# A change to a kernel

A Trainium2 kernel in raw Bass for eight cores. Each change is traced through the code before it is run; then its result is given, and at the end why.

## The inputs

From the reference program:

~~~python
D_MODEL = 2048
BATCH = 1
SEQ = 8192
DEPTH = 1
MIX_WIDTH = D_MODEL
ATTN_WIDTH = MIX_WIDTH // 2
GMLP_WIDTH = MIX_WIDTH - ATTN_WIDTH
N_DIFF_HEADS = 8
DIFF_HEAD_DIM = ATTN_WIDTH // (2 * N_DIFF_HEADS)
DIFF_V_DIM = 2 * DIFF_HEAD_DIM
N_GMLP_GROUPS = 8
GMLP_GROUP_DIM = GMLP_WIDTH // N_GMLP_GROUPS
CHUNK = 128
Q_BLOCK = 128
ROPE_THETA = 10000.0
D_FF = -(-8 * D_MODEL // (3 * 256)) * 256
RMS_EPS = 1e-6
LN_EPS = 1e-5
SUBLN_EPS = 1e-5
Q_WIDTH = 2 * N_DIFF_HEADS * DIFF_HEAD_DIM
K_WIDTH = Q_WIDTH
V_WIDTH = N_DIFF_HEADS * DIFF_V_DIM
IN_PROJ_WIDTH = Q_WIDTH + K_WIDTH + V_WIDTH + 2 * GMLP_WIDTH
def setup_inputs(seed: int = 0) -> dict:
    key = jax.random.key(seed)
    ks = jax.random.split(key, 20)
    f32 = jnp.float32
    nrm = lambda k, shape, s: jax.random.normal(k, shape, f32) * s
    gain = lambda k, shape: 1.0 + 0.01 * jax.random.normal(k, shape, f32)
    x = jax.random.normal(ks[0], (BATCH, SEQ, D_MODEL), f32)
    offset = jax.random.randint(ks[1], (BATCH, 1), 0, 1024, dtype=jnp.int32)
    positions = jnp.arange(SEQ, dtype=jnp.int32)[None, :] + offset
    return {
        "x": x,
        "positions": positions,
        "pre_mix_g": gain(ks[2], (DEPTH, D_MODEL)),
        "w_in": nrm(ks[3], (DEPTH, D_MODEL, IN_PROJ_WIDTH), D_MODEL ** -0.5),
        "lambda_q1": nrm(ks[4], (DEPTH, DIFF_HEAD_DIM), 0.1),
        "lambda_k1": nrm(ks[5], (DEPTH, DIFF_HEAD_DIM), 0.1),
        "lambda_q2": nrm(ks[6], (DEPTH, DIFF_HEAD_DIM), 0.1),
        "lambda_k2": nrm(ks[7], (DEPTH, DIFF_HEAD_DIM), 0.1),
        "subln_g": gain(ks[8], (DEPTH, DIFF_V_DIM)),
        "gmlp_ln_g": gain(ks[9], (DEPTH, GMLP_WIDTH)),
        "gmlp_ln_b": nrm(ks[10], (DEPTH, GMLP_WIDTH), 0.01),
        "w_s": nrm(ks[11], (DEPTH, N_GMLP_GROUPS, CHUNK, CHUNK), CHUNK ** -0.5),
        "b_s": nrm(ks[12], (DEPTH, N_GMLP_GROUPS, CHUNK), 0.01),
        "w_out": nrm(ks[13], (DEPTH, MIX_WIDTH, D_MODEL), MIX_WIDTH ** -0.5),
        "post_mix_g": gain(ks[14], (DEPTH, D_MODEL)),
        "pre_ffn_g": gain(ks[15], (DEPTH, D_MODEL)),
        "w_gate": nrm(ks[16], (DEPTH, D_MODEL, D_FF), D_MODEL ** -0.5),
        "w_up": nrm(ks[17], (DEPTH, D_MODEL, D_FF), D_MODEL ** -0.5),
        "w_down": nrm(ks[18], (DEPTH, D_FF, D_MODEL), D_FF ** -0.5),
        "post_ffn_g": gain(ks[19], (DEPTH, D_MODEL)),
    }
~~~

## The kernel

This version passes the check below. Parts that the changes do not touch are left out, as marked.

~~~python
import math
import numpy as np
import ml_dtypes
from contextlib import ExitStack
import concourse.bass as bass
import concourse.mybir as mybir
from concourse.bass_utils import run_bass_kernel_spmd
F32 = mybir.dt.float32
BF16 = mybir.dt.bfloat16
I32 = mybir.dt.int32
AF = mybir.ActivationFunctionType
ALU = mybir.AluOpType
AX = mybir.AxisListType
NCORES = 8
S = 8192
D = 2048
TOK = S // NCORES
NT = TOK // 128
NTA = S // 128
KC = D // 128
CW = 512
NCH = S // CW
DFF = 5632
NG = DFF // 512
INW = 5120
LAMBDA_INIT = 0.8 - 0.6 * math.exp(-0.3 * 0)
RMS_EPS = 1e-6
LN_EPS = 1e-5
SUBLN_EPS = 1e-5
PI = math.pi
SC = 1.0 - 2e-6
C1 = 6.28125
C2 = 2 * PI - C1
ROUND = 12582912.0
NW = 2 * NCH
LAST = NW - 1
SB0 = 16512
KB = 1024
class Chain:
    def __init__(self, eng, sem):
        self.eng = eng
        self.sem = sem
        self.n = 0
    def __call__(self, ins):
        ins.then_inc(self.sem, 1)
        self.n += 1
        self.eng.wait_ge(self.sem, self.n)
def build_nc():
    nc = bass.Bass("TRN2", target_bir_lowering=False)
    dt = nc.dram_tensor
    def din(name, shape, dtype=F32):
        return dt(name, shape, dtype, kind="ExternalInput").ap()
# ... lines 53 to 76 left out
    r_scr = dt("r_scr", [NCH, CW], F32).ap()
# ... lines 78 to 80 left out
    sem = lambda name: es.enter_context(nc.semaphore(name))
# ... lines 82 to 93 left out
    Vp = [at("Vpa", 124.5, [128, 4, 4, 132], BF16), at("Vpb", 128.625, [128, 4, 4, 132], BF16)]
# ... lines 95 to 98 left out
    rb = [at("rba", 180.75, [128, CW], F32), at("rbb", 182.75, [128, CW], F32)]
    rt = [at("rt%d" % i, 184.75 + 2 * i, [128, CW], F32) for i in range(4)]
# ... lines 101 to 127 left out
    NGU = 5
# ... lines 129 to 138 left out
    ps = es.enter_context(nc.psum_tensor("ps", [128, 8, 512], F32))
# ... lines 140 to 144 left out
    halfpi_set = sem("halfpi_set")
    ones_set = sem("ones_set")
    lam_sums = sem("lam_sums")
    lam_exps = sem("lam_exps")
# ... lines 149 to 152 left out
    ang_ready = sem("ang_ready")
    tab_ready = sem("tab_ready")
    tab_out = [sem("tab_out0"), sem("tab_out1")]
    tb_in = [sem("tb_in0"), sem("tb_in1")]
    tab_scaled = sem("tab_scaled")
    xtok_in = [sem("xtok_in0"), sem("xtok_in1")]
    xrow_in = [sem("xrow_in0"), sem("xrow_in1")]
    x_ssq = sem("x_ssq")
    r_var = sem("r_var")
    r_ln = sem("r_ln")
    r_ready = sem("r_ready")
    r_stored = sem("r_stored")
    rb_in = sem("rb_in")
    x0_in = [sem("x0_in%d" % i) for i in range(4)]
    xT_in = [sem("xT_in0"), sem("xT_in1")]
    wq_in = [sem("wq_in%d" % i) for i in range(4)]
    wq_scaled = sem("wq_scaled")
    q_mm = sem("q_mm")
    q_read = sem("q_read")
    q_rot = sem("q_rot")
    q_out = [sem("q_out0"), sem("q_out1")]
    gm_in = [sem("gm_in%d" % i) for i in range(4)]
    gm_scaled = [sem("gm_scaled%d" % i) for i in range(4)]
    pj_mm = sem("pj_mm")
    gv_gelu = sem("gv_gelu")
# ... lines 178 to 183 left out
    gate_mm = sem("gate_mm")
    gate_read = sem("gate_read")
    u_mul = sem("u_mul")
    u_gelu = sem("u_gelu")
    u_done = sem("u_done")
    cat_out = sem("cat_out")
    cat_in = sem("cat_in")
    wk_in = [sem("wk_in%d" % i) for i in range(4)]
    wv_in = [sem("wv_in0"), sem("wv_in1")]
    wk_scaled = sem("wk_scaled")
    wv_scaled = sem("wv_scaled")
    kv_mm = sem("kv_mm")
    kv_read = sem("kv_read")
    k_rot = sem("k_rot")
    k_in = [sem("k_in0"), sem("k_in1")]
    sc_mm = sem("sc_mm")
    exp_done = sem("exp_done")
    av_mm = sem("av_mm")
    oacc_ev = sem("oacc_ev")
    o_var = sem("o_var")
    o_ln = sem("o_ln")
    o_rs_set = sem("o_rs_set")
    head_done = sem("head_done")
    c_tr = sem("c_tr")
    c_evA = sem("c_evA")
# ... lines 209 to 217 left out
    m_std = sem("m_std")
    x1_ready = sem("x1_ready")
    x1_out = [sem("x1_out0"), sem("x1_out1")]
    n_ssq = sem("n_ssq")
    n_var = sem("n_var")
    n_std = sem("n_std")
    d_hb = sem("d_hb")
    d_tr = sem("d_tr")
    d_evA = sem("d_evA")
# ... lines 227 to 243 left out
    def psbf(b):
        return ps[:, b, :].bitcast(BF16)
    def smc(i, n=1):
        return sm[:, i:i + n]
    def row_bcast(d):
        return d.partition_broadcast(128).rearrange("p o f -> p (o f)")
    lt = sm[:, 0:64]
# ... lines 251 to 258 left out
    U_TILES = [(4 * ci + f, tc) for ci in range(2) for tc in range(2) for f in range(4)]
    HEADS_AT = [(15, 4), (15, 5), (15, 6), (15, 7), (16, 0), (16, 1), (16, 3), (16, 5)]
    def kv_bank(j, u):
        return 4 + u % 4 if j == 0 else 7
    UNITS = [(0, c, f, tc) for tc in range(2) for c in range(2) for f in range(2)]
    UNITS += [(g, c, f, tc) for g in range(1, NG) for c in range(2) for f in range(2) for tc in range(2)]
    def last_use(p):
        g, c = p // 4, p // 2 % 2
        return 8 * g + (4 * c + 4 if g else 2 * c + 6)
    @block.sync
    def _(e):
        def load_pos(i):
            for g in range(4):
                c = 4 * i + g
                e.dma_start(out=posi[i][32 * g:32 * g + 32, :],
                            in_=pos_d[:, c * CW:(c + 1) * CW].partition_broadcast(32).rearrange("p o f -> p (o f)")
                            ).then_inc(pos_in[i], 16)
        def store_tables(i):
            e.wait_ge(tab_ready, i + 1)
            for s in range(2):
                e.dma_start(out=tab_scr[s, 128 * i:128 * i + 128, :], in_=tabst[i % 2][:, s, :]).then_inc(tab_out[i % 2], 16)
        def load_tables(q):
            c = q % NCH
            for g in range(4):
                e.dma_start(out=tb[q % 2][32 * g:32 * g + 32, :, :],
                            in_=tab_scr[:, 32 * c:32 * c + 32, :].rearrange("s f t -> f s t")).then_inc(tb_in[q % 2], 16)
        def store_r(c):
            e.wait_ge(r_ready, c + 1)
            e.dma_start(out=r_scr[c].rearrange("(t p) -> p t", p=128), in_=r[:, 4 * c:4 * c + 4],
                        allow_slow_non_contiguous=True).then_inc(r_stored, 16)
            e.wait_ge(r_stored, 16 * (c + 1))
        def broadcast_r(q):
            e.dma_start(out=rb[q % 2], in_=row_bcast(r_scr[q % NCH:q % NCH + 1, :])).then_inc(rb_in, 16)
        def shuffle_queries(n):
            c, g = n // 4, n % 4
            e.wait_ge(q_rot, n + 1)
            for m in range(4):
                for half in range(2):
                    row = (m % 2) * 64 + half * 32
                    e.dma_start(out=qT[row:row + 32, 2 * g + m // 2, c * CW:(c + 1) * CW],
                                in_=kst[n % 2][32 * m:32 * m + 32, half, :]).then_inc(q_out[n % 2], 16)
        def shuffle_keys(j, g):
            e.wait_ge(k_rot, 2 * j + g + 1)
            for m in range(4):
                for half in range(2):
                    row = (m % 2) * 64 + half * 32
                    e.dma_start(out=Kc[j % 2][row:row + 32, 2 * g + m // 2, :],
                                in_=kst[g][32 * m:32 * m + 32, half, :]).then_inc(k_in[g], 16)
        e.dma_start(out=g1c, in_=g1c_d).then_inc(g1c_in, 16)
        e.dma_start(out=invf, in_=invf_d).then_inc(invf_in, 16)
        load_pos(0)
        e.dma_start(out=lamb[:], in_=row_bcast(lam_d)).then_inc(consts_in, 16)
        e.dma_start(out=gscb, in_=row_bcast(subg_d)).then_inc(consts_in, 16)
        e.dma_start(out=identb[:], in_=ident_d).then_inc(consts_in, 16)
        for i in range(1, 4):
# ... lines 314 to 331 left out
        e.wait_ge(tab_ready, 4)
        e.dma_start(out=lnG[:], in_=row_bcast(lng_d)).then_inc(gmlp_in, 16)
        e.dma_start(out=lnB[:], in_=row_bcast(lnb_d)).then_inc(gmlp_in, 16)
        e.dma_start(out=bsb[:], in_=row_bcast(bs_d)).then_inc(gmlp_in, 16)
        store_r(2)
        e.wait_ge(u_done, 16)
        e.dma_start(out=cat_scr, in_=catT).then_inc(cat_out, 16)
        shuffle_keys(0, 0)
        shuffle_keys(0, 1)
        for j in range(LAST):
            q = j + 2
            if q < NW:
                e.wait_ge(k_rot, 2 * (q - 1))
                load_tables(q)
                if 2 < q < NCH:
                    store_r(q)
                e.wait_ge(tab_scaled, q - 1)
                broadcast_r(q)
            if j == 16:
                e.wait_ge(x_ssq, NTA)
                e.dma_start(out=catT, in_=cat_scr).then_inc(cat_in, 16)
            shuffle_keys(j + 1, 0)
            shuffle_keys(j + 1, 1)
        e.wait_ge(kv_read, 8 * NW)
        e.wait_ge(k_rot, 2 * NW)
        for g in range(2):
            e.wait_ge(k_in[g], 128 * NW)
        e.dma_start(out=g2b, in_=row_bcast(g2_d)).then_inc(g2_in, 16)
        e.dma_start(out=g3b, in_=row_bcast(g3_d)).then_inc(g3_in, 16)
        for t in range(NT):
            if t >= 1:
                e.wait_ge(x1_ready, t)
                e.dma_start(out=x1_scr[(t - 1) * 128:t * 128, :], in_=mx[(t - 1) % 2]).then_inc(x1_out[(t - 1) % 2], 16)
            e.dma_start(out=xres, in_=xall_d[t * 128:(t + 1) * 128, :]).then_inc(xr_in, 16)
        e.wait_ge(x1_ready, NT)
        e.dma_start(out=x1_scr[(NT - 1) * 128:NT * 128, :], in_=mx[(NT - 1) % 2]).then_inc(x1_out[(NT - 1) % 2], 16)
        e.wait_ge(d_hb, NT)
        e.dma_start(out=g4b, in_=row_bcast(g4_d)).then_inc(g4_in, 16)
        for t in range(NT):
            if t == 0:
                e.wait_ge(u_mm, 8 * NG)
                for b in range(2):
                    e.wait_ge(x1_out[b], 64)
            if t >= NGU:
                e.wait_ge(y_ready, t - NGU + 1)
# ... lines 377 to 383 left out
    def _(e):
# ... lines 385 to 407 left out
        for b in range(2):
            e.memset(Vp[b][:, :, :, 128:132], 1.0).then_inc(ones_set, 1)
        e.wait_ge(pj_mm, 24)
        e.dma_start(out=wv, in_=wv_d[0]).then_inc(wv_in[0], 16)
        def load_xtok(T):
            e.wait_ge(x_ssq, T - 1)
            e.dma_start(out=xtok[T % 2], in_=xall_d[T * 128:(T + 1) * 128, :]).then_inc(xrow_in[T % 2], 16)
        def load_chunk(q):
            e.wait_ge(kv_mm, 8 * (q - 1))
            e.dma_start(out=xT[q % 2][:], in_=xT_d[q % NCH]).then_inc(xT_in[q % 2], 16)
        e.wait_ge(cat_out, 16)
        for j in range(LAST):
            c = j + 3
            if c < NCH:
                load_xtok(4 * c)
                load_xtok(4 * c + 1)
            if j == 15:
                e.wait_ge(kv_mm, 8 * NCH)
                e.dma_start(out=wv, in_=wv_d[1]).then_inc(wv_in[1], 16)
            if j + 2 < NW:
                load_chunk(j + 2)
            if c < NCH:
                load_xtok(4 * c + 2)
                load_xtok(4 * c + 3)
            if j == 14:
                e.wait_ge(kv_mm, 8 * NCH - 4)
                for g in range(2):
                    e.dma_start(out=wk[:, g, :, :], in_=wk_d[2 + g]).then_inc(wk_in[2 + g], 16)
        for n, done in enumerate((8 * LAST, 8 * LAST + 4, 8 * NW, 8 * NW)):
            e.wait_ge(kv_mm, done)
            e.dma_start(out=wob[n], in_=wout_d[n]).then_inc(wo_in[n], 16)
        def load_piece(p):
            e.dma_start(out=gub[p % NGU], in_=wgu_d[p]).then_inc(gu_in[p % NGU], 16)
        def load_down(g):
            for hf in range(2):
                e.dma_start(out=wdb[g % 2][hf], in_=wd_d[2 * g + hf]).then_inc(wd_in[g % 2], 16)
        e.wait_ge(c_tr, NT)
        load_piece(0)
        load_piece(1)
        e.wait_ge(d_mm, 32)
        load_piece(2)
        load_piece(3)
        e.wait_ge(d_tr, 2 * NT)
        load_piece(4)
        e.wait_ge(d_hb, NT)
        for b in range(2):
            e.wait_ge(x1_out[b], 64)
        load_down(0)
        e.wait_ge(x1_ready, NT)
        load_down(1)
        for p in range(NGU, 4 * NG):
            e.wait_ge(u_mm if (p - NGU) % 2 else g_mm, last_use(p - NGU))
            load_piece(p)
            if p % 4 == 3 and 3 <= p // 4 <= NG - 1:
                e.wait_ge(dn_mm, 32 * (p // 4 - 2))
                load_down(p // 4 - 1)
        e.wait_ge(dn_mm, 32 * (NG - 2))
        load_down(NG - 1)
    @block.tensor
    def _(e):
        def transpose_half(rows, half, bank):
            pb = psbf(bank)
            for i in range(8):
                k = half * 8 + i
                ins = e.transpose(pb[:, i * 128:(i + 1) * 128], rows[:, k * 128:(k + 1) * 128], identb[:])
            return ins
        for n in range(8):
# ... lines 475 to 481 left out
            for ab in range(2):
                for k in range(KC):
                    if n == 0 and ab == 0 and k % 4 == 0:
                        e.wait_ge(x0_in[k // 4], 16)
                    ins = e.matmul(ps[:, 2 * (n % 4) + ab, :], wq[:, g, k, ab * 128:(ab + 1) * 128], xT[c][:, k, :],
                                   start=k == 0, stop=k == KC - 1)
            ins.then_inc(q_mm, 1)
        def gate_matmul(t):
            e.wait_ge(vln_ready, t + 1)
            if t >= 2:
                e.wait_ge(gate_read, t - 1)
            else:
                e.wait_ge(q_read, 7 + t)
            b = 4 + 2 * (t % 2)
            vl = vlnb[t % 2]
            for g in range(8):
                ins = e.matmul(ps[:, b + g // 4, (g % 4) * 128:(g % 4 + 1) * 128], vl[:, g * 128:(g + 1) * 128],
                               wsT[:, g * 128:(g + 1) * 128], start=True, stop=True)
            ins.then_inc(gate_mm, 1)
        for hf in range(2):
# ... lines 502 to 504 left out
            for t in range(NT):
                v = 8 * hf + t
                if v < 4:
                    e.wait_ge(q_read, 5 + v // 2)
                else:
                    e.wait_ge(gv_gelu, v - 3)
                for k in range(KC):
# ... lines 512 to 516 left out
        for i, (fc, tc) in enumerate(U_TILES):
            if i % 8 == 0:
                e.wait_ge(gm_scaled[i // 8], 1)
            if i < 4:
                e.wait_ge(gv_gelu, 13 + i)
            else:
                e.wait_ge(u_mul, i - 3)
            for k in range(KC):
                ins = e.matmul(ps[:, i % 4, :], gm[fc // 4][:, k, (fc % 4) * 128:(fc % 4 + 1) * 128],
                               xT[tc][:, k, :], start=k == 0, stop=k == KC - 1)
            ins.then_inc(pj_mm, 1)
            if i < 4:
                gate_matmul(4 + i)
        def kv_half(j, u, half):
            n = 8 * j + u
            X, bank = xT[j % 2], kv_bank(j, u)
            if half == 0:
                if j == 0:
                    if u < 4:
                        e.wait_ge(gate_read, NT)
                    else:
                        e.wait_ge(kv_read, n - 3)
                else:
                    e.wait_ge(kv_read, n)
                if u == 0 and j >= 2:
                    e.wait_ge(xT_in[j % 2], 16 * (j // 2 + j % 2))
                if j % NCH == 0 and u in (0, 2):
                    e.wait_ge(wk_scaled, 2 * (j // NCH) + u // 2 + 1)
            if j % NCH == 0 and u == 4:
                e.wait_ge(wv_scaled, 4 * (j // NCH) + 2 * half + 2)
            for k in range(8 * half, 8 * half + 8):
                if u < 4:
                    ins = e.matmul(ps[:, bank, :], wk[:, u // 2, k, (u % 2) * 128:(u % 2 + 1) * 128], X[:, k, :],
                                   start=k == 0, stop=k == KC - 1)
                else:
                    ins = e.matmul(ps[:, bank, :], X[:, k, (u - 4) * 128:(u - 3) * 128], wv[:, k, :],
                                   start=k == 0, stop=k == KC - 1)
            if half == 1:
                ins.then_inc(kv_mm, 1)
        def scores(s):
            j, h, qc, e2 = s // 16, s % 16 // 4, s % 4 // 2, s % 2
            head = 4 * (j // NCH) + h
            if s % 16 in (0, 8):
                e.wait_ge(k_in[s % 16 // 8], 128 * (j + 1))
            qs = slice(qc * 512, (qc + 1) * 512)
            for i in range(2):
                if s >= 1:
                    e.wait_ge(exp_done, 2 * s - 1 + i)
                ksl = slice((2 * e2 + i) * 128, (2 * e2 + i + 1) * 128)
                e.matmul(ps[:, 2 * i, :], Kc[j % 2][0:64, h, ksl], qT[0:64, head, qs], start=True, stop=True)
                e.matmul(ps[:, 2 * i + 1, :], Kc[j % 2][64:128, h, ksl], qT[64:128, head, qs],
                         start=True, stop=True).then_inc(sc_mm, 1)
        def values(n, part):
            j, h = n // 8, n % 8 // 2
            e.wait_ge(exp_done, 4 * n + 4)
            if part == 0 and n >= 1:
                e.wait_ge(oacc_ev, n)
            if n % 8 == 0 and part == 0:
                e.wait_ge(kv_read, 8 * j + 8)
            for m in range(4 * part, 4 * part + 4):
                for kt in range(4):
                    ins = e.matmul(ps[:, 4 + m // 3, (m % 3) * 130:(m % 3) * 130 + 129], Eb[n % 2][:, kt, m * 128:(m + 1) * 128],
                                   Vp[j % 2][:, kt, h, 0:129], start=kt == 0, stop=kt == 3)
            ins.then_inc(av_mm, 1)
        for u in range(8):
            kv_half(0, u, 0)
            kv_half(0, u, 1)
        e.wait_ge(u_mul, 16)
        e.wait_ge(q_out[0], 512)
        e.wait_ge(q_out[1], 512)
        e.wait_ge(ones_set, 2)
        scores(0)
        e.wait_ge(kv_read, 8)
        for s in range(16 * NW):
            j, b, e2 = s // 16, s % 16 // 2, s % 2
            if s + 1 < 16 * NW:
                scores(s + 1)
            if e2 == 0:
                if s >= 1 and (b >= 1 or j >= 1) and (j < LAST or b == 0):
                    kv_half(j + 1 if b else j, (b - 1) % 8, 1)
                if s >= 2:
                    values(s // 2 - 1, 0)
            else:
                if s >= 2:
                    values(s // 2 - 1, 1)
                if j < LAST:
                    kv_half(j + 1, b, 0)
        values(8 * NW - 1, 0)
        values(8 * NW - 1, 1)
        def out_half(t, heads):
            for n in range(4):
                u = 4 * t + n
                if not heads:
                    if t == 0:
                        e.wait_ge(wo_in[n], 16)
                    if u >= 6:
                        e.wait_ge(d_ev, u - 5)
                for k in range(8):
                    src = catH if heads else catT
                    ins = e.matmul(ps[:, u % 6, :], src[:, k, t * 128:(t + 1) * 128], wob[n][:, k if heads else 8 + k, :],
                                   start=not heads and k == 0, stop=heads and k == 7)
                if heads:
                    ins.then_inc(d_mm, 1)
        def out_tile(t):
            for n in range(4):
                u = 4 * t + n
                if u >= 6:
                    e.wait_ge(d_ev, u - 5)
                for k in range(KC):
                    src = catT if k < 8 else catH
                    ins = e.matmul(ps[:, u % 6, :], src[:, k % 8, t * 128:(t + 1) * 128], wob[n][:, (k + 8) % 16, :],
                                   start=k == 0, stop=k == KC - 1)
                ins.then_inc(d_mm, 1)
        def turn_heads(t):
            e.wait_ge(head_done, 15 if t < 4 else 16)
            if t >= 4:
                e.wait_ge(c_evV if t % 2 else c_evA, t // 2 - 1)
            pb = psbf(4 + t % 4)
            for k in range(8):
                ins = e.transpose(pb[:, k * 128:(k + 1) * 128], ob[:, t, k * 128:(k + 1) * 128], identb[:])
            ins.then_inc(c_tr, 1)
        def transpose_tile(t):
            e.wait_ge(d_hb, t + 1)
            if t >= 1:
                e.wait_ge(d_evA, t)
                e.wait_ge(d_evV, t)
            transpose_half(hb[t % 2], 0, 6).then_inc(d_tr, 1)
            transpose_half(hb[t % 2], 1, 7).then_inc(d_tr, 1)
# ... lines 645 to 662 left out
        def down(first, groups):
# ... lines 664 to 666 left out
            for i in range(32):
# ... lines 668 to 676 left out
                ins.then_inc(dn_mm, 1)
        e.wait_ge(exp_done, 32 * NW)
        e.wait_ge(oacc_ev, 8 * NW)
        e.wait_ge(cat_in, 16)
        out_half(0, False)
# ... lines 682 to 709 left out
    def _(e):
        chain = Chain(e, act_seq)
        def sines(i):
            e.wait_ge(ang_ready, i + 1)
            if i >= 2:
                e.wait_ge(tab_out[i % 2], 32)
            e.activation(tabst[i % 2][:, 1, :], ang, AF.Sin, scale=SC)
            e.activation(tabst[i % 2][:, 0, :], kk, AF.Sin, scale=-SC, bias=halfpi).then_inc(tab_ready, 1)
        def load_xtok(T):
            if T >= 2:
                e.wait_ge(x_ssq, T - 1)
            e.dma_start(out=xtok[T % 2], in_=xall_d[T * 128:(T + 1) * 128, :]).then_inc(xtok_in[T % 2], 16)
        def square(T):
            e.wait_ge(xtok_in[T % 2], 16 * (T // 2 + 1))
            e.activation(xtok[T % 2], xtok[T % 2], AF.Square, accum_out=ssq[:, T:T + 1]).then_inc(x_ssq, 1)
            if T + 2 < 12:
                load_xtok(T + 2)
        def root(c):
            v = var[:, 4 * c:4 * c + 4]
            e.wait_ge(r_var, c + 1)
            e.activation(v, v, AF.Ln).then_inc(r_ln, 1)
            e.wait_ge(r_ln, c + 1)
            e.activation(r[:, 4 * c:4 * c + 4], v, AF.Exp, scale=-0.5).then_inc(r_ready, 1)
        def scale_gm(ci, k):
            ins = e.activation(gm[ci][:, k, :], gm[ci][:, k, :], AF.Copy, scale=g1c[:, k:k + 1])
            if k == KC - 1:
                ins.then_inc(gm_scaled[ci], 1)
# ... lines 737 to 742 left out
        for T in range(4):
# ... lines 744 to 747 left out
        for T in range(4, 8):
# ... lines 749 to 754 left out
        for T in range(8, 12):
# ... lines 756 to 758 left out
        for t in range(NT):
            e.wait_ge(pj_mm, t + 1)
            e.activation(gvf[:, t, 0:512], ps[:, t % 4, :], AF.Gelu, scale=r[:, t:t + 1],
                         accum_out=smc(440 + 2 * t)).then_inc(gv_gelu, 1)
            scale_gm(3, 2 * t)
            scale_gm(3, 2 * t + 1)
        def ln_normalise(t):
            e.wait_ge(ln_bias, t + 1)
            e.activation(gvf[:, t, :], gvf[:, t, :], AF.Identity, scale=smc(490 + t), bias=smc(500 + t)).then_inc(ln_norm, 1)
        e.wait_ge(gmlp_in, 48)
        for t in range(NT):
            e.wait_ge(pj_mm, 8 + t + 1)
            e.activation(gvf[:, t, 512:1024], ps[:, t % 4, :], AF.Gelu, scale=r[:, t:t + 1],
                         accum_out=smc(440 + 2 * t + 1)).then_inc(gv_gelu, 1)
            e.wait_ge(gv_gelu, 8 + t + 1)
# ... lines 774 to 783 left out
        for i in range(16):
# ... lines 785 to 788 left out
            if i < 8:
                scale_gm(1, 2 * i)
                scale_gm(1, 2 * i + 1)
            else:
                if i == 8:
                    e.wait_ge(wk_in[0], 16)
                    e.wait_ge(wk_in[1], 16)
                g = (i - 8) // 4
                for k in range(4 * (i % 4), 4 * (i % 4) + 4):
                    ins = e.activation(wk[:, g, k, :], wk[:, g, k, :], AF.Copy, scale=g1c[:, k:k + 1])
                if i % 4 == 3:
                    ins.then_inc(wk_scaled, 1)
        e.wait_ge(wv_in[0], 16)
        for k in range(KC):
            ins = e.activation(wv[:, k, :], wv[:, k, :], AF.Copy, scale=g1c[:, k:k + 1])
            if k % 4 == 3:
                ins.then_inc(wv_scaled, 1)
        def head_root(f):
            e.wait_ge(o_var, f + 1)
            e.activation(o_lnv, o_ssq, AF.Ln).then_inc(o_ln, 1)
            e.wait_ge(o_ln, f + 1)
            e.activation(o_rs, o_lnv, AF.Exp, scale=-0.5).then_inc(o_rs_set, 1)
        HEAD_ROOTS = {16 * j + 2 * b + 4: f for f, (j, b) in enumerate(HEADS_AT)}
        HEAD_ROOTS.update({16 * LAST + 2 * b + 7: 8 + b for b in range(5)})
        e.wait_ge(u_done, 16)
        for s in range(16 * NW):
            for i in range(2):
                e.wait_ge(sc_mm, 2 * s + i + 1)
                if i == 0 and s % 2 == 0 and s >= 4:
                    e.wait_ge(av_mm, s - 2)
                e.activation(Eb[s // 2 % 2][:, 2 * (s % 2) + i, :], ps[:, 2 * i:2 * i + 2, :].rearrange("p a b -> p (a b)"), AF.Exp,
                             scale=0.125).then_inc(exp_done, 1)
            if s % 16 == 2 and 2 < s // 16 + 2 < NCH:
                root(s // 16 + 2)
            if s in HEAD_ROOTS:
                head_root(HEAD_ROOTS[s])
        for f in range(13, 16):
            head_root(f)
        def heads_evict(t):
            e.wait_ge(c_tr, t + 1)
            e.activation(catH[:, :, t * 128:(t + 1) * 128], psbf(4 + t % 4).rearrange("p (k t) -> p k t", t=128),
                         AF.Copy).then_inc(c_evA, 1)
        for t in range(0, NT, 2):
            heads_evict(t)
        def unit_square(u):
            e.wait_ge(d_mm, u + 1)
            if u >= 4:
                e.wait_ge(d_sq, u - 3)
            e.activation(junk[:, u % 4 * 512:(u % 4 + 1) * 512], ps[:, u % 6, :], AF.Square, accum_out=smc(96 + u)).then_inc(d_sq, 1)
        def mix_root(t):
            e.wait_ge(m_var, t + 1)
            e.activation(smc(136 + t), smc(136 + t), AF.Sqrt).then_inc(m_std, 1)
        def x1_root(t):
            e.wait_ge(x1_ready, t + 1)
            e.wait_ge(d_sq, min(4 * t + 6, 32))
            e.activation(junk, mx[t % 2], AF.Square, accum_out=smc(144 + t)).then_inc(n_ssq, 1)
            e.wait_ge(n_var, t + 1)
            e.activation(smc(152 + t), smc(152 + t), AF.Sqrt).then_inc(n_std, 1)
        def h2_evict(t):
            e.wait_ge(d_tr, 2 * t + 1)
            e.activation(h2T[0][:, :, t * 128:(t + 1) * 128], psbf(6).rearrange("p (k t) -> p k t", t=128),
                         AF.Copy).then_inc(d_evA, 1)
        def silu(v):
            e.wait_ge(g_mm, v + 1)
            if v >= 2:
                e.wait_ge(prod_done, v - 1)
            e.activation(sgt[v % 2], ps[:, v % 2, :], AF.Silu).then_inc(silu_done, 1)
# ... lines 856 to 881 left out
    def _(e):
        chain = Chain(e, dve_seq)
        def angles(i):
# ... lines 885 to 888 left out
            e.wait_ge(pos_read, i + 1)
            chain(e.tensor_scalar(ang, ang, invf, None, ALU.mult))
            chain(e.tensor_scalar(kk, ang, 1.0 / (2 * PI), ROUND, ALU.mult, ALU.add))
            chain(e.tensor_scalar(kk, kk, -ROUND, None, ALU.add))
            chain(e.scalar_tensor_tensor(ang, kk, -C1, ang, ALU.mult, ALU.add))
            chain(e.scalar_tensor_tensor(ang, kk, -C2, ang, ALU.mult, ALU.add))
            chain(e.tensor_scalar(kk, ang, 1.0 / (2 * PI), ROUND, ALU.mult, ALU.add))
            chain(e.tensor_scalar(kk, kk, -ROUND, None, ALU.add))
            chain(e.scalar_tensor_tensor(ang, kk, -2 * PI, ang, ALU.mult, ALU.add))
            e.scalar_tensor_tensor(kk, ang, -1.0, ang, ALU.mult, ALU.max).then_inc(ang_ready, 1)
        def scale_wq(g):
            e.wait_ge(wq_in[g], 16)
            for k in range(KC):
                ins = e.tensor_scalar(wq[:, g, k, :], wq[:, g, k, :], g1c[:, k:k + 1], None, ALU.mult)
            ins.then_inc(wq_scaled, 1)
        def r_variance(c):
            e.wait_ge(x_ssq, 4 * c + 4)
            e.tensor_scalar(var[:, 4 * c:4 * c + 4], ssq[:, 4 * c:4 * c + 4], 1.0 / D, RMS_EPS,
                            ALU.mult, ALU.add).then_inc(r_var, 1)
        def scale_tables(q):
            e.wait_ge(tb_in[q % 2], 64 * (q // 2 + 1))
            e.wait_ge(rb_in, 16 * (q + 1))
            e.tensor_tensor(tb[q % 2][:, 0, :], tb[q % 2][:, 0, :], rb[q % 2], ALU.mult)
            e.tensor_tensor(tb[q % 2][:, 1, :], tb[q % 2][:, 1, :], rb[q % 2], ALU.mult).then_inc(tab_scaled, 1)
            e.wait_ge(tab_scaled, q + 1)
        def q_rope(n):
            c = n // 4
            ct, st = tb[c][:, 0, :], tb[c][:, 1, :]
            pa, pb = ps[:, 2 * (n % 4), :], ps[:, 2 * (n % 4) + 1, :]
            e.wait_ge(q_mm, n + 1)
            if n >= 1:
                e.wait_ge(q_rot, n)
            e.tensor_tensor(rt[0], pa, ct, ALU.mult)
            e.tensor_tensor(rt[1], pa, st, ALU.mult)
            e.tensor_tensor(rt[2], pb, st, ALU.mult)
            e.tensor_tensor(rt[3], pb, ct, ALU.mult).then_inc(q_read, 1)
            e.wait_ge(q_read, n + 1)
            if n >= 2:
                e.wait_ge(q_out[n % 2], 128 * (n // 2))
            e.tensor_tensor(kst[n % 2][:, 0, :], rt[0], rt[2], ALU.subtract)
            e.tensor_tensor(kst[n % 2][:, 1, :], rt[3], rt[1], ALU.add).then_inc(q_rot, 1)
        e.wait_ge(invf_in, 16)
        angles(0)
# ... lines 932 to 943 left out
        e.reduce_sum(smc(291), lt, AX.X).then_inc(lam_sums, 1)
        chain(e.tensor_scalar(gscb, gscb, 1.0 - LAMBDA_INIT, None, ALU.mult))
        r_variance(0)
        scale_tables(0)
# ... lines 948 to 965 left out
        def ln_stats(t):
            mean, gss, gvar, rs, nb = smc(460 + t), smc(470 + t), smc(480 + t), smc(490 + t), smc(500 + t)
            e.wait_ge(ln_ssq, t + 1)
            chain(e.reduce_sum(mean, smc(440 + 2 * t, 2), AX.X))
            chain(e.tensor_scalar(mean, mean, 1.0 / 1024, None, ALU.mult))
            chain(e.tensor_tensor(gvar, mean, mean, ALU.mult))
            chain(e.scalar_tensor_tensor(gvar, gss, 1.0 / 1024, gvar, ALU.mult, ALU.subtract))
            e.tensor_scalar(gvar, gvar, LN_EPS, None, ALU.add).then_inc(ln_var, 1)
            e.wait_ge(ln_rs, t + 1)
            e.scalar_tensor_tensor(nb, mean, -1.0, rs, ALU.mult, ALU.mult).then_inc(ln_bias, 1)
        def ln_affine(t):
            e.wait_ge(ln_norm, t + 1)
            chain(e.tensor_tensor(gvf[:, t, :], gvf[:, t, :], lnG, ALU.mult))
            if t >= 2:
                e.wait_ge(gate_mm, t - 1)
            e.tensor_tensor(vlnb[t % 2], gvf[:, t, :], lnB, ALU.add).then_inc(vln_ready, 1)
            e.wait_ge(vln_ready, t + 1)
        def gate_bias(t):
            b = 4 + 2 * (t % 2)
            e.wait_ge(gate_mm, t + 1)
            e.tensor_tensor(gvf[:, t, :], ps[:, b:b + 2, :].rearrange("p a b -> p (a b)"), bsb, ALU.add).then_inc(gate_read, 1)
        def u_scale(i):
            fc, tc = U_TILES[i]
            e.wait_ge(pj_mm, 16 + i + 1)
            if i >= 2:
                e.wait_ge(u_gelu, i - 1)
            e.tensor_tensor(ut[i % 2], ps[:, i % 4, :], rb[tc], ALU.mult).then_inc(u_mul, 1)
        def u_product(i):
            fc, tc = U_TILES[i]
            e.wait_ge(u_gelu, i + 1)
            e.wait_ge(gate_read, 4 * tc + 4)
            e.tensor_tensor(catT[:, fc, tc * 512:(tc + 1) * 512].rearrange("p (t c) -> p t c", c=128),
                            ug[i % 2].rearrange("p (t c) -> p t c", c=128),
                            gvf[:, 4 * tc:4 * tc + 4, fc * 128:(fc + 1) * 128], ALU.mult).then_inc(u_done, 1)
# ... lines 1000 to 1008 left out
        e.wait_ge(x_ssq, 12)
        e.wait_ge(q_rot, 8)
        for i in range(16):
            u_scale(i)
            if i < 4:
                gate_bias(4 + i)
            if i >= 1:
                u_product(i - 1)
        u_product(15)
        def unit_evict(j, u):
            n = 8 * j + u
            pin = ps[:, kv_bank(j, u), :]
            e.wait_ge(kv_mm, n + 1)
            if u < 4:
                g = u // 2
                ct, st = tb[j % 2][:, 0, :], tb[j % 2][:, 1, :]
                if u % 2 == 0:
                    if 2 * j + g >= 1:
                        e.wait_ge(k_rot, 2 * j + g)
                    e.tensor_tensor(rt[0], pin, ct, ALU.mult)
                    e.tensor_tensor(rt[1], pin, st, ALU.mult).then_inc(kv_read, 1)
                else:
                    e.tensor_tensor(rt[2], pin, st, ALU.mult)
                    e.tensor_tensor(rt[3], pin, ct, ALU.mult).then_inc(kv_read, 1)
                    e.wait_ge(kv_read, n + 1)
                    if j >= 1:
                        e.wait_ge(k_in[g], 128 * j)
                    e.tensor_tensor(kst[g][:, 0, :], rt[0], rt[2], ALU.subtract)
                    e.tensor_tensor(kst[g][:, 1, :], rt[3], rt[1], ALU.add).then_inc(k_rot, 1)
            else:
                T = 4 * (j % NCH) + u - 4
                e.tensor_scalar(Vp[j % 2][:, u - 4, :, 0:128], pin.rearrange("p (h d) -> p h d", d=128),
                                r[:, T:T + 1], None, ALU.mult).then_inc(kv_read, 1)
        def oacc_evict(j, b):
            n = 8 * j + b
            p2 = ps[:, 4:6, 0:390].rearrange("p a (c d) -> p a c d", d=130)[:, :, :, 0:129]
            p1 = ps[:, 6, 0:260].rearrange("p (c d) -> p c d", d=130)[:, :, 0:129]
            o2 = oacc[:, b, 0:6, 0:129].rearrange("p (a c) d -> p a c d", a=2)
            o1 = oacc[:, b, 6:8, 0:129]
            e.wait_ge(av_mm, 2 * n + 2)
            if j % NCH == 0:
                e.tensor_copy(o2, p2)
                e.tensor_copy(o1, p1).then_inc(oacc_ev, 1)
            else:
                e.wait_ge(oacc_ev, n - 7)
                e.tensor_tensor(o2, p2, o2, ALU.add)
                e.tensor_tensor(o1, p1, o1, ALU.add).then_inc(oacc_ev, 1)
        def square(T):
            x = xtok[T % 2]
            e.wait_ge(xrow_in[T % 2], 16 * ((T - 12) // 2 + 1))
            e.scalar_tensor_tensor(x, x, 1.0, x, ALU.mult, ALU.mult, accum_out=ssq[:, T:T + 1]).then_inc(x_ssq, 1)
        def scale_wk(g):
            e.wait_ge(wk_in[2 + g], 16)
            for k in range(KC):
                ins = e.tensor_scalar(wk[:, g, k, :], wk[:, g, k, :], g1c[:, k:k + 1], None, ALU.mult)
            ins.then_inc(wk_scaled, 1)
        def scale_wv(piece):
            e.wait_ge(wv_in[1], 16)
            for k in range(4 * piece, 4 * piece + 4):
                ins = e.tensor_scalar(wv[:, k, :], wv[:, k, :], g1c[:, k:k + 1], None, ALU.mult)
            ins.then_inc(wv_scaled, 1)
        def head_combine(f):
            b = f % 8
            a = oacc[:, b, :, 0:128]
            o = oacc[:, b, 0:4, 0:128]
            o2 = oacc[:, b, 4:8, 0:128]
            e.wait_ge(oacc_ev, 8 * (NCH * (f // 8 + 1) - 1) + b + 1)
            chain(e.reciprocal(o_rcp, oacc[:, b, :, 128]))
            chain(e.tensor_scalar(o_rcp[:, 4:8], o_rcp[:, 4:8], neglam, None, ALU.mult))
            chain(e.tensor_tensor(a, a, o_rcp.unsqueeze(2).to_broadcast([128, 8, 128]), ALU.mult))
            chain(e.tensor_tensor(o, o, o2, ALU.add))
# ... lines 1080 to 1082 left out
        def head_finish(f):
            b, qc = f % 8, f % 2
            head = 4 * (f // 8) + b // 2
            o = oacc[:, b, 0:4, 0:128]
            e.wait_ge(o_rs_set, f + 1)
            chain(e.tensor_tensor(o, o, o_rs.unsqueeze(2).to_broadcast([128, 4, 128]), ALU.mult))
            e.tensor_tensor(ob[:, 4 * qc:4 * qc + 4, head * 128:(head + 1) * 128], o,
                            gscb.unsqueeze(1).to_broadcast([128, 4, 128]), ALU.mult).then_inc(head_done, 1)
            e.wait_ge(head_done, f + 1)
# ... lines 1092 to 1138 left out
        def heads_evict(t):
            e.wait_ge(c_tr, t + 1)
            e.tensor_copy(catH[:, :, t * 128:(t + 1) * 128], psbf(4 + t % 4).rearrange("p (k t) -> p k t", t=128)
                          ).then_inc(c_evV, 1)
        for t in range(1, NT, 2):
            heads_evict(t)
        def out_evict(u):
            e.wait_ge(d_sq, u + 1)
            if u >= 8 and u % 4 == 0:
                e.wait_ge(x1_out[u // 4 % 2], 16 * (u // 8))
            e.tensor_copy(mx[u // 4 % 2][:, u % 4 * 512:(u % 4 + 1) * 512], ps[:, u % 6, :]).then_inc(d_ev, 1)
        def mix_norm(t):
            m, rs = mx[t % 2], smc(136 + t)
            e.wait_ge(d_sq, 4 * t + 4)
            chain(e.reduce_sum(smc(128 + t), smc(96 + 4 * t, 4), AX.X))
            e.tensor_scalar(rs, smc(128 + t), 1.0 / D, RMS_EPS, ALU.mult, ALU.add).then_inc(m_var, 1)
            e.wait_ge(m_std, t + 1)
            chain(e.reciprocal(rs, rs))
            e.wait_ge(d_ev, 4 * t + 4)
            chain(e.scalar_tensor_tensor(m, m, rs, g2b, ALU.mult, ALU.mult))
            e.wait_ge(xr_in, 16 * (t + 1))
            e.tensor_tensor(m, m, xres, ALU.add).then_inc(x1_ready, 1)
        def x1_norm(t):
            rs = smc(152 + t)
            e.wait_ge(n_ssq, t + 1)
            e.tensor_scalar(rs, smc(144 + t), 1.0 / D, RMS_EPS, ALU.mult, ALU.add).then_inc(n_var, 1)
            e.wait_ge(n_std, t + 1)
            chain(e.reciprocal(rs, rs))
            if t >= 2:
                e.wait_ge(d_tr, 2 * (t - 1))
            e.scalar_tensor_tensor(hb[t % 2], mx[t % 2], rs, g3b, ALU.mult, ALU.mult).then_inc(d_hb, 1)
        def h2_evict(t):
            e.wait_ge(d_tr, 2 * t + 2)
            e.tensor_copy(h2T[1][:, :, t * 128:(t + 1) * 128],
                          psbf(7).rearrange("p (k t) -> p k t", t=128)).then_inc(d_evV, 1)
        def product(v):
            g, c, f, tc = UNITS[v]
            e.wait_ge(u_mm, v + 1)
            e.wait_ge(silu_done, v + 1)
            if v % 8 == 0 and g >= 2:
                e.wait_ge(dn_mm, 32 * (g - 1))
            e.tensor_tensor(actT[g % 2][:, 2 * c + f, tc * 512:(tc + 1) * 512], ps[:, 2 + v % 2, :], sgt[v % 2],
                            ALU.mult).then_inc(prod_done, 1)
        def accumulate(w):
            t, n = w % 32 // 4, w % 4
            part = acc[t][:, n * 512:(n + 1) * 512]
            e.wait_ge(dn_mm, w + 1)
            if w < 32:
                e.tensor_copy(part, ps[:, 4 + w % 4, :]).then_inc(dn_acc, 1)
            else:
                e.wait_ge(dn_acc, w - 31)
                e.tensor_tensor(part, ps[:, 4 + w % 4, :], part, ALU.add).then_inc(dn_acc, 1)
        def final_norm(t):
            rs = smc(168 + t)
            e.wait_ge(f_ssq, t + 1)
            e.tensor_scalar(rs, smc(160 + t), 1.0 / D, RMS_EPS, ALU.mult, ALU.add).then_inc(f_var, 1)
            e.wait_ge(f_std, t + 1)
            chain(e.reciprocal(rs, rs))
            chain(e.scalar_tensor_tensor(acc[t], acc[t], rs, g4b, ALU.mult, ALU.mult))
            e.wait_ge(x1_in[t % NGU], 16 * (t // NGU + 1))
            e.tensor_tensor(acc[t], acc[t], x1b[t % NGU], ALU.add).then_inc(y_ready, 1)
# ... lines 1200 to 1238 left out
def make_in_maps(x, positions, pre_mix_g, w_in, lambda_q1, lambda_k1, lambda_q2, lambda_k2,
# ... lines 1240 to 1247 left out
    def halves_in_groups(w):
        w = w.reshape(KC, 128, 4, 4, 2, 32).transpose(2, 1, 0, 4, 3, 5)
        return np.ascontiguousarray(w.reshape(4, 128, KC, 256))
    def blocks(w):
        n = w.shape[1] // 512
        return np.ascontiguousarray(w.reshape(KC, 128, n, 512).transpose(2, 1, 0, 3))
    def gate_up_pieces(wg, wu):
        w = np.stack([wg, wu]).reshape(2, KC, 128, 2 * NG, 256).transpose(3, 0, 2, 1, 4)
        return np.ascontiguousarray(w.reshape(4 * NG, 128, KC, 256))
    common = {
        "invf": np.ascontiguousarray(np.tile(invf, 4)[:, None]),
# ... lines 1259 to 1286 left out
def kernel(**inputs):
    in_maps = make_in_maps(**inputs)
    nc = build_nc()
    res = run_bass_kernel_spmd(nc, in_maps, core_ids=list(range(NCORES)))
    out = np.concatenate([np.asarray(r["out"], dtype=np.float32) for r in res.results], axis=0)
    return out[None, :, :]
~~~

## The check

Each version is built for the chip and then run in the instruction-level simulator with its race detector on. The run must end, and the outputs must be finite and agree with the reference within bounds. A version can fail by a data race, a semaphore race, a deadlock, NaN or inf, wrong values, a read of memory that it has not written, or a refusal by the build. The simulator fills memory that was never written with NaN and refuses most reads of bytes that still belong to an earlier tile. The race detector takes semaphore waits and drains, with what follows from them, as order. Queue order serves between TensorE's matmuls and transposes, except in the row-tile case below; on another engine it does not order a compute instruction's write after an earlier compute instruction's read, whatever the distance. It also counts as data races, when nothing orders them, two engines on one PSUM bank and 32-partition quadrant, reads included; two matmuls from different row tiles of one tiling mode into one bank and quadrant; and two Pool instructions in which different Q7 cores both read or both write the same 16 partitions, the cores being counted from each operand's start partition. A wait on an engine's compute instruction covers its earlier compute instructions. Most reads of SBUF or PSUM bytes last written under another tensor's name are refused, padding included.

## Change 1, to the kernel above

~~~diff
--- before.py
+++ after.py
@@ -449,15 +449,17 @@
         load_piece(3)
         e.wait_ge(d_tr, 2 * NT)
         load_piece(4)
-        e.wait_ge(d_hb, NT)
-        for b in range(2):
-            e.wait_ge(x1_out[b], 64)
-        load_down(0)
-        e.wait_ge(x1_ready, NT)
-        load_down(1)
         for p in range(NGU, 4 * NG):
             e.wait_ge(u_mm if (p - NGU) % 2 else g_mm, last_use(p - NGU))
             load_piece(p)
+            if p == 6:
+                e.wait_ge(d_hb, NT)
+                for b in range(2):
+                    e.wait_ge(x1_out[b], 64)
+                load_down(0)
+            if p == 11:
+                e.wait_ge(x1_ready, NT)
+                load_down(1)
             if p % 4 == 3 and 3 <= p // 4 <= NG - 1:
                 e.wait_ge(dn_mm, 32 * (p // 4 - 2))
                 load_down(p // 4 - 1)
@@ -527,7 +529,7 @@
             ins.then_inc(pj_mm, 1)
             if i < 4:
                 gate_matmul(4 + i)
-        def kv_half(j, u, half):
+        def kv_part(j, u, half):
             n = 8 * j + u
             X, bank = xT[j % 2], kv_bank(j, u)
             if half == 0:
@@ -543,8 +545,8 @@
                 if j % NCH == 0 and u in (0, 2):
                     e.wait_ge(wk_scaled, 2 * (j // NCH) + u // 2 + 1)
             if j % NCH == 0 and u == 4:
-                e.wait_ge(wv_scaled, 4 * (j // NCH) + 2 * half + 2)
-            for k in range(8 * half, 8 * half + 8):
+                e.wait_ge(wv_scaled, 4 * (j // NCH) + half + 3)
+            for k in range(11 * half, 16 if half else 11):
                 if u < 4:
                     ins = e.matmul(ps[:, bank, :], wk[:, u // 2, k, (u % 2) * 128:(u % 2 + 1) * 128], X[:, k, :],
                                    start=k == 0, stop=k == KC - 1)
@@ -566,21 +568,21 @@
                 e.matmul(ps[:, 2 * i, :], Kc[j % 2][0:64, h, ksl], qT[0:64, head, qs], start=True, stop=True)
                 e.matmul(ps[:, 2 * i + 1, :], Kc[j % 2][64:128, h, ksl], qT[64:128, head, qs],
                          start=True, stop=True).then_inc(sc_mm, 1)
-        def values(n, part):
+        def values(n):
             j, h = n // 8, n % 8 // 2
             e.wait_ge(exp_done, 4 * n + 4)
-            if part == 0 and n >= 1:
+            if n >= 1:
                 e.wait_ge(oacc_ev, n)
-            if n % 8 == 0 and part == 0:
+            if n % 8 == 0:
                 e.wait_ge(kv_read, 8 * j + 8)
-            for m in range(4 * part, 4 * part + 4):
+            for m in range(8):
                 for kt in range(4):
                     ins = e.matmul(ps[:, 4 + m // 3, (m % 3) * 130:(m % 3) * 130 + 129], Eb[n % 2][:, kt, m * 128:(m + 1) * 128],
                                    Vp[j % 2][:, kt, h, 0:129], start=kt == 0, stop=kt == 3)
             ins.then_inc(av_mm, 1)
         for u in range(8):
-            kv_half(0, u, 0)
-            kv_half(0, u, 1)
+            kv_part(0, u, 0)
+            kv_part(0, u, 1)
         e.wait_ge(u_mul, 16)
         e.wait_ge(q_out[0], 512)
         e.wait_ge(q_out[1], 512)
@@ -592,17 +594,13 @@
             if s + 1 < 16 * NW:
                 scores(s + 1)
             if e2 == 0:
-                if s >= 1 and (b >= 1 or j >= 1) and (j < LAST or b == 0):
-                    kv_half(j + 1 if b else j, (b - 1) % 8, 1)
+                if (b >= 1 or j >= 1) and (j < LAST or b == 0):
+                    kv_part(j + 1 if b else j, (b - 1) % 8, 1)
                 if s >= 2:
-                    values(s // 2 - 1, 0)
-            else:
-                if s >= 2:
-                    values(s // 2 - 1, 1)
-                if j < LAST:
-                    kv_half(j + 1, b, 0)
-        values(8 * NW - 1, 0)
-        values(8 * NW - 1, 1)
+                    values(s // 2 - 1)
+            elif j < LAST:
+                kv_part(j + 1, b, 0)
+        values(8 * NW - 1)
         def out_half(t, heads):
             for n in range(4):
                 u = 4 * t + n
@@ -803,6 +801,11 @@
             ins = e.activation(wv[:, k, :], wv[:, k, :], AF.Copy, scale=g1c[:, k:k + 1])
             if k % 4 == 3:
                 ins.then_inc(wv_scaled, 1)
+        def value_evict(j, u):
+            T = 4 * (j % NCH) + u - 4
+            e.wait_ge(kv_mm, 8 * j + u + 1)
+            e.activation(Vp[j % 2][:, u - 4, :, 0:128], ps[:, kv_bank(j, u), :].rearrange("p (h d) -> p h d", d=128),
+                         AF.Copy, scale=r[:, T:T + 1]).then_inc(kv_read, 1)
         def head_root(f):
             e.wait_ge(o_var, f + 1)
             e.activation(o_lnv, o_ssq, AF.Ln).then_inc(o_ln, 1)
@@ -811,15 +814,23 @@
         HEAD_ROOTS = {16 * j + 2 * b + 4: f for f, (j, b) in enumerate(HEADS_AT)}
         HEAD_ROOTS.update({16 * LAST + 2 * b + 7: 8 + b for b in range(5)})
         e.wait_ge(u_done, 16)
+        e.wait_ge(ones_set, 2)
+        for u in range(4, 8):
+            value_evict(0, u)
         for s in range(16 * NW):
+            j, b = s // 16, s % 16 // 2
             for i in range(2):
                 e.wait_ge(sc_mm, 2 * s + i + 1)
                 if i == 0 and s % 2 == 0 and s >= 4:
-                    e.wait_ge(av_mm, s - 2)
+                    e.wait_ge(av_mm, s // 2 - 1)
                 e.activation(Eb[s // 2 % 2][:, 2 * (s % 2) + i, :], ps[:, 2 * i:2 * i + 2, :].rearrange("p a b -> p (a b)"), AF.Exp,
                              scale=0.125).then_inc(exp_done, 1)
             if s % 16 == 2 and 2 < s // 16 + 2 < NCH:
                 root(s // 16 + 2)
+            if s % 2 == 1 and b == 0 and j >= 1:
+                value_evict(j, 7)
+            if s % 2 == 1 and b >= 5 and j < LAST:
+                value_evict(j + 1, b - 1)
             if s in HEAD_ROOTS:
                 head_root(HEAD_ROOTS[s])
         for f in range(13, 16):
@@ -1018,8 +1029,8 @@
         def unit_evict(j, u):
             n = 8 * j + u
             pin = ps[:, kv_bank(j, u), :]
-            e.wait_ge(kv_mm, n + 1)
             if u < 4:
+                e.wait_ge(kv_mm, n + 1)
                 g = u // 2
                 ct, st = tb[j % 2][:, 0, :], tb[j % 2][:, 1, :]
                 if u % 2 == 0:
@@ -1035,17 +1046,13 @@
                         e.wait_ge(k_in[g], 128 * j)
                     e.tensor_tensor(kst[g][:, 0, :], rt[0], rt[2], ALU.subtract)
                     e.tensor_tensor(kst[g][:, 1, :], rt[3], rt[1], ALU.add).then_inc(k_rot, 1)
-            else:
-                T = 4 * (j % NCH) + u - 4
-                e.tensor_scalar(Vp[j % 2][:, u - 4, :, 0:128], pin.rearrange("p (h d) -> p h d", d=128),
-                                r[:, T:T + 1], None, ALU.mult).then_inc(kv_read, 1)
         def oacc_evict(j, b):
             n = 8 * j + b
             p2 = ps[:, 4:6, 0:390].rearrange("p a (c d) -> p a c d", d=130)[:, :, :, 0:129]
             p1 = ps[:, 6, 0:260].rearrange("p (c d) -> p c d", d=130)[:, :, 0:129]
             o2 = oacc[:, b, 0:6, 0:129].rearrange("p (a c) d -> p a c d", a=2)
             o1 = oacc[:, b, 6:8, 0:129]
-            e.wait_ge(av_mm, 2 * n + 2)
+            e.wait_ge(av_mm, n + 1)
             if j % NCH == 0:
                 e.tensor_copy(o2, p2)
                 e.tensor_copy(o1, p1).then_inc(oacc_ev, 1)
~~~

### Trace

1. The diff, hunk by hunk.
 - Pool queue: `load_down(0)` and `load_down(1)` move behind `load_piece(6)` and `load_piece(11)`, with their waits (`d_hb`, `x1_out`, `x1_ready`); buffers `wdb`, `gub`.
 - `kv_half` becomes `kv_part`, with k split 0..10 and 11..15; the `wv_scaled` wait becomes 3, then 4 (plus 4 in the second pass).
 - `values(n)` does m 0..7 in one call, with one `av_mm` increment instead of two; banks 4 to 6.
 - The main TensorE loop is rearranged to match.
 - ScalarE gains `value_evict`: it reads the PSUM bank of units 4..7, writes `Vp`, scales by `r`, and increments `kv_read`. It also gains an `ones_set` wait, and its `av_mm` wait becomes `s // 2 - 1`.
 - VectorE's `unit_evict` loses its u >= 4 branch; its `kv_mm` wait moves under `u < 4`; `oacc_evict` waits for `av_mm` n + 1.

2. Weight loads. Can `load_down` moved later starve `down`? `last_use(0)` = 6 and `last_use(1)` = 6, so p = 5 waits `g_mm` 6 and p = 6 waits `u_mm` 6, all units of group 0. p = 11 has p - 5 = 6, g = 1, c = 1, giving 8 + 8 = 16 on `g_mm`, the end of group 1's gates. `load_down(2)` at p = 15 waits `dn_mm` 32. None of the first two loads waits on a down product. The memory-reuse waits travel with the loads; pieces 5 and 6 go to `gub[0]` and `gub[1]`, which already held pieces 0 and 1. The order of `down` against the units is left out, so nothing more is claimed.

3. Split at k = 11. The first part reads `wv` k 0..10, pieces 0, 1 and 2, so 3 increments are needed; the second reads up to 15, piece 3, so 4. The counts match. For the second pass (j = 16) they are 7 and 8. Where VectorE calls `scale_wv` is left out. `start=k == 0` and `stop=k == KC - 1` still fall once each per group.

4. `av_mm` counts. The exp at even s writes `Eb[s // 2 % 2]`, last read by `values(s // 2 - 2)`, which brings `av_mm` to s/2 - 1. At s = 4 the wait is 1, `values(0)`. At the last even s, 510, it is 254, `values(253)`. `oacc_evict` for n waits n + 1. The counts agree.

5. Can ScalarE and TensorE block each other in steady state? TensorE finishes unit (j+1, b-1) at s = 16j + 2b; ScalarE evicts it after the exps of s = 16j + 2b + 1, whose scores were issued before that part. TensorE then issues scores for 16j + 2b + 2, waiting only on those exps, and `kv_part(j + 1, b, 0)` waits for `kv_read` n. For b = 5 the evicted unit is 4, for b = 7 unit 6, and unit 7 goes at b = 0 of the next j. `values(8j)` runs at s = 16j + 2, after that evict at s = 16j + 1. No cycle shows in the printed lines.

6. Operands of `value_evict`. ScalarE may read fp32 PSUM and write bf16 SBUF, and `r[:, T:T+1]` is a per-partition scale. Is `r`, written by ScalarE's own Exp, ordered before this read? `store_r` waits `r_ready`, then `broadcast_r`, `tab_scaled`, the key eviction, `kv_read`, the later matmul and `kv_mm` follow; that chain reaches `value_evict`. For `Vp[(j+1) % 2]`, the old reader `values(8j - 1)` precedes scores that ScalarE has waited for. The ones columns 128:132 are disjoint and `ones_set` is awaited.

7. `kv_read` now has two writers. For units 0..3 VectorE increments it, for units 4..7 ScalarE. Does a count still name one set of evictions? For j >= 1 the matmul of unit n waits `kv_read` n, so every earlier eviction is complete before unit n exists, and eviction n follows `kv_mm` n + 1. Increments there form one sequence, and the count is unambiguous.

8. For j = 0 the wait is different: `if u < 4: e.wait_ge(gate_read, NT)` and `else: e.wait_ge(kv_read, n - 3)`. Units 0..3 go to banks 4..7 with no `kv_read` wait. Unit 4 (bank 4) waits 1, unit 5 (bank 5) waits 2, unit 6 waits 3, unit 7 waits 4. Before the change all eight came from VectorE in order, so 2 meant units 0 and 1 read.

9. Hand run. VectorE evicts unit 0: `kv_read` = 1. TensorE does unit 4, `kv_mm` = 5. ScalarE, past `u_done` 16 and `ones_set` 2, runs `value_evict(0, 4)`: `kv_read` = 2. TensorE's unit 5 wait for 2 is then met while VectorE's unit 1 may still be reading bank 5. Does any line order unit 1's read before ScalarE's unit 4 eviction? `value_evict` waits only `kv_mm` 5; unit 4's matmuls wait `kv_read` 1, which only unit 0 can supply, plus `wv_scaled`, which ScalarE itself supplied. `u_done` comes from `u_product(15)`, unrelated to unit 1. Nothing orders them, so the value 2 can be reached either by unit 1 or by unit 4.

10. The same ambiguity hits VectorE: after unit 1's multiplies, `e.wait_ge(kv_read, n + 1)` with n = 1 waits for 2, intended to confirm its own writes of `rt[2]` and `rt[3]` before they are read. The Trainium skill's Vector engine page says a same-engine read after write needs a semaphore; here unit 0 plus ScalarE's unit 4 can satisfy it. Unit 3's wait for 4 and TensorE's waits for 3 and 4 are open in the same way.

11. Weighing. In ordinary timing VectorE is likely to finish unit 1 long before unit 4's sixteen matmuls and ScalarE's copy end, so values would probably come out right. The check judges by order, though, and the ambiguous wait exists on every schedule in chunk 0, early in the run. The bank 5 hazard is its consequence, a data race by the same gap; the semaphore report is expected first. The forecast is a semaphore race on `kv_read`.

Verdict before the run: it fails with a semaphore race (chance of passing: 8 in 100).

### Result

The version failed with a semaphore race.

~~~text
SemaphoreRace: Activation (I-24666) increments semaphore 181:kv_read from 4 to 5 and is not ordered after DVE (I-28350)'s wait for it >= 2, which can be met by DVE (I-28349) (incremented it to 2) and also by this update: on hardware the wait may pass after either.
~~~

## Trying a fix

Steps 8 to 10 found this: Activation's 4 to 5 on `kv_read` is a `value_evict(0, u)` increment, and DVE's wait for 2 is unit 1's `n + 1`. ScalarE must follow all four key evictions; one wait also protects TensorE's waits for 1 to 4.

~~~diff
--- before.py
+++ after.py
@@ -816,4 +816,5 @@
         e.wait_ge(u_done, 16)
         e.wait_ge(ones_set, 2)
+        e.wait_ge(kv_read, 4)
         for u in range(4, 8):
             value_evict(0, u)
~~~

Only VectorE can bring `kv_read` to 4, so every ScalarE increment now follows those that the waits for 1 to 4 count, and bank 5 is safe. VectorE's key units need nothing that ScalarE supplies after `u_done`, so no cycle shows. From chunk 1 the matmuls' waits order both writers. The remaining risk is the left-out placement of `scale_wv`, now needed up to count 7 at unit 4's first part, and of `down`; both look less likely than a pass. Chance of passing: 84 in 100.

The patched version failed with a semaphore race.

~~~text
SemaphoreRace: DVE (I-29319) waits for semaphore $132 rb_in >= 256, which can be met by SP (I-668) (incremented it to 256) and also by SP (I-693) (incremented it to 272): on hardware the wait may pass after either.
~~~

### A second try, on top of the first

The `kv_read` race is gone; another, which it hid, now shows. DVE's wait for 256 is `scale_tables(15)`; SP I-668 and I-693 are `broadcast_r(15)` and `broadcast_r(16)`. The second waits for `k_rot` 30 and `tab_scaled` 15, which shows only `scale_tables(14)` done. Up to q = 15, `store_r(q)` runs first and waits for its own DMA on `r_stored`, likely supplying the missing order; at q = 16 it is skipped. Both DMAs can thus be in flight on one semaphore, and parts of both can make up 256. Moving the value evictions and their `kv_mm` waits off VectorE likely exposed this. A repair must hold each broadcast until the preceding one was awaited: `tab_scaled` at q says so. That count serves every q in the loop.

~~~diff
--- before.py
+++ after.py
@@ -346,5 +346,5 @@
                 if 2 < q < NCH:
                     store_r(q)
-                e.wait_ge(tab_scaled, q - 1)
+                e.wait_ge(tab_scaled, q)
                 broadcast_r(q)
             if j == 16:
~~~

`tab_scaled` reaches q only after `scale_tables(q - 1)` passed its `rb_in` wait for 16q, so `broadcast_r(q)` can no longer help to meet it, and the older reader of `rb[q % 2]` stays covered. No cycle shows: the tables and broadcast for q - 1 were issued one turn earlier, and the following `shuffle_keys(j + 1, 0)` needs that scaling anyway. A third hidden fault, such as the left-out `scale_wv` or `down` placement, remains the main risk. Chance of passing: 77 in 100.

The patched version passed the check.

The run confirms that both reported races are gone and that neither wait deadlocks; the patched version was not run on a chip. The last patch cures the `rb_in` gap. `broadcast_r(q)` loses its overlap with `scale_tables(q - 1)`; two `rb_in` semaphores are an alternative. "ScalarE must follow" in the first cause is too strong, since separate counters would also serve. "A repair must hold each broadcast until the preceding one was awaited" is too strong as well: two semaphores, or a wait by SP itself for `rb_in` 16q before `broadcast_r(q)`, would also meet the rule. The roles of `store_r` and of the moved evictions and waits were guesses about left-out lines.

## Why change 1 failed

For a wait for at least a count, an increment that it did not count is safe when ordered after the wait, or after the increments that it counted. It races when ordered after neither and the wait can also be met by it, as both messages say. In the starting kernel VectorE made all eight `kv_read` increments in queue order, which protected the chunk 0 waits.

The second fault falls under the same rule, with DMA completions in place of compute increments. Issue order on one queue does not order two completions across the DMA engines, so the queue alone supplies neither of the two orders. SP's printed waits before `broadcast_r(16)` are the same in the starting kernel, which passed; the printed lines do not settle what kept the check quiet there.

On a chip, an early pass on `kv_read` could overwrite bank 5 during a read. An early pass on `rb_in` could scale the tables with a partly landed row. Whether timing ever allows either is not run.

The trace in hindsight. The forecast was right, and steps 8 to 10 decided it. One detail of step 5 is false: the scores for 16j + 2b + 2 do not wait only on those exps, because at `s % 16 in (0, 8)`, that is for b = 3 and b = 7, `scores` also waits for `k_in`. That wait depends on key units whose matmuls TensorE has already issued. They waited for `kv_read` and so for ScalarE's evictions of the chunk before, but for none that is still to come, so the step's conclusion stands.

The trace did not look at `rb_in`, whose lines the diff leaves alone; that race showed only once the first was mended. Step 2 left the order of `down` open and step 3 the call place of `scale_wv`. The patched version keeps both edits as they were and passes, as it does the `av_mm` counts of step 4.

To carry over. When part of a job moves to another engine but keeps incrementing the same semaphore, take each wait on it and test whether those of the new engine's increments that the wait does not count on are ordered after it, or after the increments that it counts, the first trip included, where start-up waits are weaker. Test the DMA semaphores of the engines whose work moved in the same way, also where the diff leaves their lines alone.
